# A change to a kernel

A Trainium2 kernel in Tile. Each change is traced through the code before it is run; then its result is given, and at the end why.

## The inputs

From the reference program:

~~~python
D_MODEL = 1024
BATCH = 1
SEQ = 512
DEPTH = 2
N_MIXERS = 2
N_GLA_LAYERS = (DEPTH + 1) // 2
N_SWA_LAYERS = DEPTH // 2
GLA_HEADS = 4
GLA_DK = D_MODEL // 2
GLA_DV = D_MODEL
GLA_HK = GLA_DK // GLA_HEADS
GLA_HV = GLA_DV // GLA_HEADS
GLA_GATE_RANK = 16
GLA_GATE_NORMALIZER = 16.0
GLA_CHUNK = 64
GLA_IN = 2 * GLA_DK + 2 * GLA_DV + GLA_GATE_RANK
SWA_HEAD_DIM = 64
SWA_Q_HEADS = D_MODEL // SWA_HEAD_DIM
SWA_GROUP = 8
SWA_KV_HEADS = SWA_Q_HEADS // SWA_GROUP
SWA_WINDOW = 128
SWA_BLOCK = SWA_WINDOW
SWA_IN = (SWA_Q_HEADS + 2 * SWA_KV_HEADS) * SWA_HEAD_DIM
D_FF = 4 * D_MODEL
NORM_EPS = 1e-6
DEPTH_2 = 1
CONV_CH = D_MODEL
CONV_WIDTH = 31
N_HEADS = 16
HEAD_DIM = 64
ATTN_DIM = N_HEADS * HEAD_DIM
DILATION_GROUPS = ((128, 1), (512, 4), (2048, 16))
ATTN_BLOCK = 128
D_FF_2 = 2816
FFN_CONV_WIDTH = 3
EPS = 1e-6
SPLITS = (2 * CONV_CH, 2 * CONV_CH + ATTN_DIM, 2 * CONV_CH + 2 * ATTN_DIM, 2 * CONV_CH + 3 * ATTN_DIM)
_drawn_inputs = setup_inputs
def setup_inputs(seed=0):
    out = dict(first_inputs(seed))
    for name, value in second_inputs(seed + 1).items():
        if name != "x":
            out[name + "_2"] = value
    return out
def setup_inputs(seed=0):
    import zlib
    import numpy as np
    out = dict(_drawn_inputs(seed))
    spreads = {}
    factors = {'gla_b_gate_up': 8.0,
     'swa_sinks': 7.848,
     'gate_b_2': 8.0,
     'conv_b_2': 8.0,
     'conv_norm_g_2': 3.541,
     'q_norm_g_2': 8.0,
     'k_norm_g_2': 8.0,
     'ffn_conv_b_2': 7.807}
    for name, (base, spread) in spreads.items():
        noise = np.random.default_rng([zlib.crc32(name.encode()), seed]).standard_normal(out[name].shape)
        drawn = base * np.exp(spread * noise) if base else spread * noise
        out[name] = __import__('jax').numpy.asarray(drawn.astype(out[name].dtype))
    for name, factor in factors.items():
        out[name] = (out[name] * factor).astype(out[name].dtype)
    return out
~~~

## The kernel

This version passes the check below. Parts that the changes do not touch are left out, as marked.

~~~python
# ... lines 1 to 5 stand in the diff
from concourse._compat import with_exitstack
F32 = mybir.dt.float32
F32R = mybir.dt.float32r
AF = mybir.ActivationFunctionType
ALU = mybir.AluOpType
AX = mybir.AxisListType
PSUM = bass.MemoryType.PSUM
P = 128
D = 1024
T = 512
NB = T // P
# ... lines 17 to 19 left out
FULL = (0, T)
HALVES = ((0, T // 2), (T // 2, T))
C_ID, C_UL, C_M, C_SWA, C_SEL, C_DIL, C_LNC = 0, 128, 384, 512, 768, 1024, 1536
# ... lines 23 to 28 left out
    same = (i // 64) == (j // 64)
# ... lines 30 to 45 left out
        self.chunks, self.run, self.ticks = chunks, run, ticks
class Task:
    def __init__(self, gen, rate):
        self.gen, self.rate, self.credit = gen, rate, 0.0
        self.done = False
    def step(self):
        try:
            next(self.gen)
        except StopIteration:
            self.done = True
    def drain(self):
# ... lines 57 to 63 stand in the diff
        def pool(name, bufs, **kw):
            return ctx.enter_context(tc.tile_pool(name=name, bufs=bufs, **kw))
        self.const = pool("const", 1)
        self.sml = pool("sml", 2)
        self.stage = pool("stage", self.N_ST)
        self.work = pool("work", self.N_T)
        self.halo = pool("halo", self.N_H)
# ... lines 71 to 73 left out
        self.items = []
        self.tasks = []
        self.pieces = deque()
        self.stages = deque()
        self.quota = 0.0
# ... lines 79 to 84 stand in the diff
    def t(self, pool, shape, tag, dt=F32, bufs=None):
        kw = {} if bufs is None else {"bufs": bufs}
        return pool.tile(shape, dt, tag=tag, name=self.name(tag), **kw)
    def w(self, dt=F32):
        return self.work.tile([P, T], dt, tag="w", name=self.name("w"))
    def small(self, n, tag):
        return self.t(self.sml, [P, n], tag)
    def pair(self):
        return (self.w(F32R), self.w(F32R))
    def acc(self):
        return self.t(self.mm, [P, T], "acc")
    def ps(self):
        return self.t(self.aux, [P, T], "aux")
# ... lines 98 to 103 stand in the diff
        for i, (w, k0, nk, c0) in enumerate(specs):
            at = 0
            while at < nk:
                kt = min(KU, nk - at)
                it.chunks.append((w, k0 + at * P, c0, kt, at, i))
                at += kt
        self.items.append(it)
        return it
    def plan(self):
        for it in self.items:
# ... lines 114 to 120 left out
    def stage_in(self):
        if not self.stages:
            return
        st = self.stages.popleft()
        w, k0, c0, kt, at, i = st["ch"]
# ... lines 126 to 128 left out
    def piece(self):
        it, st, a, b = self.pieces.popleft()
        w, k0, c0, kt, at, i = st["ch"]
        hi, lo = self.pair()
        n = (b - a) * 256
# ... lines 134 to 140 stand in the diff
        it.left -= 1
        if b == kt:
            self.stage_in()
    def pump(self, w=1.0):
        self.quota += w * self.per_tick
        while self.quota >= 1 and self.pieces and self.pieces[0][0] is self.next:
            self.quota -= 1
            self.piece()
    def task(self, gen, rate=1.0):
        t = Task(gen, rate)
        self.tasks.append(t)
        return t
    def tick(self, w=1.0):
        for t in list(self.tasks):
            t.credit += w * t.rate
            while t.credit >= 1 and not t.done:
                t.credit -= 1
                t.step()
        self.tasks = [t for t in self.tasks if not t.done]
    def go(self):
        for i, it in enumerate(self.items):
# ... lines 162 to 168 left out
    def mmF(self, ps, w, i, s, xs, seg, ks=range(8), first=True, last=True):
        a, b = seg
        todo = []
        c = slice(s * P, s * P + P)
        for k in ks:
# ... lines 174 to 180 stand in the diff
        for k in ks:
# ... lines 182 to 188 stand in the diff
        f = (seg[1] - seg[0]) / T * len(ks) / 8
        self.pump(f)
        evac(n, ps, seg)
        self.tick(f)
    def tileT(self, w, i, xs, b, evac, ks=range(8)):
        ps = self.acc()[:, :256]
        self.mmT(ps, w, i, xs, b, ks)
        f = 0.5 * len(ks) / 8
        self.pump(f)
        evac(b, ps)
        self.tick(f)
    def itemsF(self, w, c0, nt, xs, evac, k0=0, nk=8):
        for n in range(0, nt, 2):
            def run(wt, n=n):
# ... lines 203 to 239 stand in the diff
        self.nc.vector.tensor_scalar(out=v[:, :n], in0=src, scalar1=scale, scalar2=EPS, op0=ALU.mult, op1=ALU.add)
# ... lines 241 to 254 stand in the diff
    nc = B.nc
    const = B.const
    cst = const.tile([P, C_DIL], F32, tag="cst", name="cst")
    nc.sync.dma_start(out=cst[:, :P], in_=I["consts"][:, 0:P])
    B.ident = ident = cst[:, C_ID:C_ID + P]
    B.ones = const.tile([P, 1], F32, tag="ones", name="ones")
    nc.vector.memset(B.ones, 1.0)
    B.mhalf = const.tile([P, 32], F32, tag="mhalf", name="mhalf")
    nc.gpsimd.memset(B.mhalf, -0.5)
    xT = const.tile([P, 8, T], F32, tag="xT", name="xT")
    cols = {}
    def vec_group(items, tag, eng):
        st = B.w()
        at = 0
        for key, ap in items:
# ... lines 270 to 273 left out
        ps = B.ps()
# ... lines 275 to 277 left out
        for key, ap in items:
# ... lines 279 to 287 left out
    def params2():
# ... lines 289 to 292 left out
        fw = I["ffn_conv_w_2"][0].rearrange("k (t p) -> (k t) p", p=P)
        vec_group([("fwA", fw[0:88])], "vec5", nc.sync)
        vec_group([("fwB", fw[88:132])], "vec6", nc.sync)
    gcol = lambda name, l: cols[name][:, 8 * l:8 * l + 8]
# ... lines 297 to 330 stand in the diff
        ex, qk, vs, sgs = {}, {}, {}, {}
        def start_block(b):
            blk = slice(b * P, (b + 1) * P)
            ss = B.small(2, "xss")
            for hf in range(2):
                x = S["x"][b][hf]
                pt = B.ps()
                for j in range(4):
                    nc.tensor.transpose(pt[:, j * P:(j + 1) * P], x[:, j * P:(j + 1) * P], ident)
                nc.vector.tensor_copy(xT[:, hf * 4:hf * 4 + 4, blk], pt.rearrange("p (j q) -> p j q", j=4))
                for j in range(hf * 4, hf * 4 + 4):
                    hi, lo = xs[j]
                    split_scaled(hi[:, blk], lo[:, blk], xT[:, j, blk], gcol("mix_pre", 0)[:, j:j + 1])
            for hf in range(2):
                q = B.w()
                nc.scalar.activation(out=q, in_=S["x"][b][hf], func=AF.Square, accum_out=ss[:, hf:hf + 1])
            nc.vector.tensor_tensor(out=ss[:, 0:1], in0=ss[:, 0:1], in1=ss[:, 1:2], op=ALU.add)
            B.rsqrt(st["r"][:, b:b + 1], ss[:, 0:1], 1.0 / D, 1)
        def ev_v(h):
            def f(b, ps):
                if b == 0:
                    vs[h] = [B.w(), B.w()]
                nc.scalar.activation(out=vs[h][b // 2][:, (b % 2) * 256:(b % 2) * 256 + 256], in_=ps, func=AF.Copy, scale=st["r"][:, b:b + 1])
            return f
        def ev_g(h):
            def f(b, ps):
# ... lines 357 to 364 stand in the diff
                nc.gpsimd.tensor_tensor(out=sg, in0=th[:, :256], in1=S["gnb"], op=ALU.mult)
# ... lines 366 to 376 stand in the diff
            setup2()
            B.tileT(wt, 1, xs, NB - 1, ev_g(0))
            st["R"] = B.w()
            B.bc_sbuf(st["R"], st["r"], FULL)
            lw = {}
            hi, lo = S["lw"]
# ... lines 383 to 425 left out
                nc.gpsimd.tensor_tensor(out=x, in0=x, in1=st["R"], op=ALU.mult)
# ... lines 427 to 437 left out
        def ev_k(h0):
            def f(n, ps, seg):
                _, ki, ke, _ = ex[h0 + n]
# ... lines 441 to 443 left out
        def core(h):
# ... lines 445 to 464 left out
            def state(p):
                for e in range(2):
# ... lines 467 to 469 left out
                    rows = slice(64 * e, 64 * e + 64)
# ... lines 471 to 507 left out
            for e in range(2):
# ... lines 509 to 511 left out
                hl = B.pair()
                B.split(hl[0], hl[1], pt)
                o.append(hl)
        def setup():
# ... lines 516 to 532 left out
        def setup2():
# ... lines 534 to 536 left out
            hi, lo = [B.w(F32R), B.w(F32R)], [B.w(F32R), B.w(F32R)]
# ... lines 538 to 558 left out
        kk = ev_k(0)
# ... lines 560 to 568 left out
            k2(n, ps, seg)
            if n == 0:
                launch(2)
# ... lines 572 to 606 stand in the diff
            nb = (seg[1] - seg[0]) // P
            c = B.small(2, "c")
# ... lines 609 to 616 stand in the diff
        us = [[] for _ in range(NCH)]
        def ev_up(ch):
            def f(n, ps, seg):
# ... lines 620 to 622 left out
                hi, lo = us[ch][n]
# ... lines 624 to 634 left out
        def ev_down(n, ps, seg):
            yw = S["yw"][n]
# ... lines 637 to 641 left out
        def down(ch):
            for c in range(0, 8, 4):
                def run(wt, c=c):
                    for n in range(4):
                        B.tileF(wt, n // 2, n % 2, us[ch], c + n, ev_first if ch == 0 else ev_down, ks=range(4))
                B.add([(w_down, ch * 512, 4, c * P), (w_down, ch * 512, 4, c * P + 256)], run, 2)
        def ev_last(n, ps, seg):
# ... lines 649 to 657 stand in the diff
            r2, r4, c = B.small(2, "r2"), B.small(2, "r4"), B.small(2, "c")
            r = st["r"][:, a // P:b // P]
            nc.vector.tensor_tensor(out=r2, in0=r, in1=r, op=ALU.mult)
            nc.vector.tensor_tensor(out=r4, in0=r2, in1=r2, op=ALU.mult)
# ... lines 662 to 670 left out
        uu = []
        r0 = (NCH - 2) * 512
        def run(wt):
            uu.extend(us[NCH - 2] + us[NCH - 1])
            for n in range(4):
# ... lines 676 to 683 stand in the diff
            self.queue, self.mid, self.stop = deque(), [], False
        def gen(self):
            while True:
                for m in self.mid:
                    m[0] += 1
                if self.mid and self.mid[0][0] >= self.l1 + self.l2:
                    self.stages[2](*self.mid.pop(0)[1:])
                for m in self.mid:
                    if m[0] == self.l1:
                        m[2] = self.stages[1](*m[1:])
                if self.queue:
                    q = self.queue.popleft()
                    self.mid.append([0, q, self.stages[0](q)])
                elif not self.mid and self.stop:
                    return
                yield
    def swa(st, o, w, sinks):
        xs = st["xs"]
        S = {}
        po = {}
        def t0(a):
# ... lines 705 to 732 stand in the diff
            for e in range(2):
                for kk in range(2):
# ... lines 735 to 741 stand in the diff
                nc.scalar.activation(out=v2(pt), in_=v2(pq), func=AF.Copy)
            else:
                nc.scalar.activation(out=pt, in_=pq, func=AF.Copy)
            return pt
        def t2(a, pt):
# ... lines 747 to 758 left out
            if b == NB - 1:
                hl = B.pair()
                B.split(hl[0], hl[1], po[j])
                o.append(hl)
        pipe = Pipe((t0, t1, t2), 4, 3)
        def setup():
            S["bq8"] = B.t(B.sml, [P, 8], "bq8", bufs=1)
# ... lines 766 to 779 stand in the diff
            S["v"] = B.w()
# ... lines 781 to 812 stand in the diff
        S = {}
        cv, o, tha, mb, ms, cs = {}, [], {}, {}, [], []
        po = {}
        def setup():
# ... lines 817 to 830 left out
        def t0(a):
            hp, b, q, k, v = a
            n = (b + 1) * P
            if b == 0:
                S["bias"] = []
                for e in range(2):
                    slope = 2.0 ** (-8.0 * (2 * hp + e + 1) / 16)
                    t = B.w()
                    nc.scalar.activation(out=t, in_=S["dil"], func=AF.Copy, scale=-slope)
# ... lines 840 to 849 stand in the diff
                    out=s[e][:, :n], in0=pp[e][:, :n], in1=S["bias"][e][:, T - n:], scale=1.0, scalar=-3.0e38, op0=ALU.add, op1=ALU.max, accum_out=mx[:, e:e + 1])
            nc.vector.tensor_scalar(out=mx, in0=mx, scalar1=-1.0, scalar2=None, op0=ALU.mult)
            for e in range(2):
# ... lines 853 to 859 stand in the diff
            n = (b + 1) * P
            pt = []
            for e in range(2):
                pq = B.ps()
# ... lines 864 to 869 left out
        def t2(a, pt):
# ... lines 871 to 877 left out
            if b == NB - 1:
                hl = B.pair()
                B.split(hl[0], hl[1], po[hp])
                o.append(hl)
        pipe = Pipe((t0, t1, t2), 2, 1)
        def ev_qkv(g, i):
            def f(b, ps):
                if (g, i) not in S:
                    S[g, i] = [B.w(), B.w()]
                dst = S[g, i][b // 2][:, (b % 2) * 256:(b % 2) * 256 + 256]
                nc.scalar.activation(out=dst, in_=ps, func=AF.Copy, scale=st["r"][:, b:b + 1])
                if i:
                    if (g, "ss") not in S:
                        S[g, "ss"] = B.small(32, "qss")
                    q = B.w()
                    nc.scalar.activation(out=q[:, :256], in_=dst, func=AF.Square)
                    c = (i - 1) * 16 + b * 4
                    nc.vector.tensor_reduce(out=S[g, "ss"][:, c:c + 4], in_=q[:, :256].rearrange("p (h d) -> p h d", d=64), axis=AX.X, op=ALU.add)
                if i == 2 and b == NB - 1:
                    B.task(prep(g), 1.0)
            return f
        def prep(g):
# ... lines 900 to 902 left out
            tr = {}
            for i in (1, 2):
                for hf in range(2):
                    t = S[g, i][hf].rearrange("p (c d) -> p c d", d=64)
                    c = (i - 1) * 16 + hf * 8
                    nc.vector.tensor_tensor(out=t, in0=t, in1=rs[:, c:c + 8].unsqueeze(2).to_broadcast([P, 8, 64]), op=ALU.mult)
            yield
            for s in range(2):
                for i in (1, 2):
                    pq = B.ps()
# ... lines 913 to 921 stand in the diff
                S["task"] = B.task(pipe.gen(), 1.0)
        def ev_gate(n, ps, seg):
            th = S["th", n] = B.w()
            nc.vector.tensor_tensor(out=th, in0=ps, in1=st["R"], op=ALU.mult)
            nc.scalar.activation(out=th, in_=th, func=AF.Tanh, scale=0.5)
        def ev_val(n, ps, seg):
            th = S["th", n]
            a = B.t(B.halo, [P, T + 32], "halo")
            nc.vector.memset(a[:, 0:30], 0.0)
            nc.vector.tensor_tensor(out=a[:, 30:30 + T], in0=ps, in1=st["R"], op=ALU.mult)
            nc.vector.scalar_tensor_tensor(out=a[:, 30:30 + T], in0=th, scalar=1.0, in1=a[:, 30:30 + T], op0=ALU.add, op1=ALU.mult)
# ... lines 933 to 944 stand in the diff
                j, a = S["convs"].popleft()
                c = cv[j] = B.w()
                nc.scalar.activation(out=c, in_=a[:, 30:30 + T], func=AF.Identity, scale=cwt[:, 30, j:j + 1], bias=cols["conv_b_2"][:, j:j + 1])
                for k in range(30):
# ... lines 949 to 958 stand in the diff
            Rc = B.w()
            B.bc_sbuf(Rc, r, FULL)
            yield
            for j in range(8):
# ... lines 963 to 966 left out
                hl = B.pair()
# ... lines 968 to 973 left out
            nc.vector.tensor_tensor(out=t, in0=ps, in1=st["R"], op=ALU.mult)
# ... lines 975 to 977 left out
            nc.vector.tensor_tensor(out=t, in0=ps, in1=st["R"], op=ALU.mult)
# ... lines 979 to 981 left out
        def ev_ya(n, ps, seg):
            t = tha[n]
            nc.vector.scalar_tensor_tensor(out=t, in0=t, scalar=1.0, in1=ps, op0=ALU.add, op1=ALU.mult)
            nc.vector.scalar_tensor_tensor(out=t, in0=t, scalar=0.5, in1=mb[n], op0=ALU.mult, op1=ALU.add)
            hl = B.pair()
            B.split(hl[0], hl[1], t)
            ms.append(hl)
# ... lines 989 to 1000 stand in the diff
            B.rsqrt(nst["r"], B.tok_sum(nst["acc"], FULL), 1.0 / D, NB)
            yield
            nst["R"] = B.w()
            B.bc_sbuf(nst["R"], nst["r"], FULL)
        QKV = (4096, 2048, 3072)
# ... lines 1006 to 1013 stand in the diff
            if g:
                for i in range(3):
                    B.itemT(w, QKV[i] + 256 * g, xs, ev_qkv(g, i))
# ... lines 1017 to 1020 left out
        for n in range(0, 8, 2):
            def run(wt, n=n):
                for s in range(2):
                    B.tileF(wt, 0, s, xs, n + s, ev_gb)
                if n == 0:
                    pipe.stop = True
                    S["task"].drain()
                for s in range(2):
                    B.tileF(wt, 1, s, o, n + s, ev_yb)
                if n == 4:
                    S["conv"].drain()
# ... lines 1032 to 1034 left out
        def run_c(wt):
            S["cn"].drain()
# ... lines 1037 to 1042 left out
    def ffn2(st):
        xs = st["xs"]
        wu, wd = I["w_up_2"][0], I["w_down_2"][0]
        S = {}
# ... lines 1047 to 1061 left out
            nc.vector.tensor_tensor(out=y[:, 2:2 + T], in0=ps, in1=st["R"], op=ALU.mult)
# ... lines 1063 to 1072 left out
        def ev_val(n, ps, seg):
# ... lines 1074 to 1079 left out
            hl = B.pair()
# ... lines 1081 to 1086 left out
        def down(i0, n, last):
            for cp in range(2):
                def run(wt, cp=cp):
                    u = [us[i] for i in range(i0, i0 + n)]
                    for c in range(2):
                        def ev(b, ps, c=c):
                            o = xo[b][cp][:, c * 256:(c + 1) * 256]
                            nc.vector.tensor_tensor(out=o, in0=o, in1=ps, op=ALU.add)
                            if last:
                                cc = cp * 512 + c * 256
                                nc.sync.dma_start(out=out[0, b * P:(b + 1) * P, cc:cc + 256], in_=o)
# ... lines 1098 to 1100 left out
        chunks = [(0, 4), (4, 4), (8, 4), (12, 4), (16, 4), (20, 2)]
        for c, (i0, n) in enumerate(chunks):
            up(i0, n)
            if c:
                down(*chunks[c - 1], False)
# ... lines 1106 to 1121 stand in the diff
        params1()
        params2()
# ... lines 1124 to 1130 stand in the diff
    g_setup()
    setup1_at = b_setup1
    S1 = [x for x in B.items if x.chunks[0][2] == 4096 and x.chunks[0][0].tensor is I["w_in_2"].tensor][0]
    r0 = S1.run
    def run_b(wt):
# ... lines 1136 to 1165 left out
~~~

## The check

Each version is built for the chip and then run in the instruction-level simulator with its race detector on. The run must end, and the outputs must be finite and agree with the reference within bounds. A version can fail by a data race, a semaphore race, a deadlock, NaN or inf, wrong values, a read of memory that it has not written, or a refusal by the build. The simulator fills memory that was never written with NaN and refuses most reads of bytes that still belong to an earlier tile. Tile gives a tile its slot at its first write; tiles of one tag take their slots in the order in which the code first writes them, while other ready work may be reordered; a deadlock over slots is found when the kernel is built. The race detector takes semaphore waits and drains, with what follows from them, as order. Queue order serves between TensorE's matmuls and transposes, except in the row-tile case below; on another engine it does not order a compute instruction's write after an earlier compute instruction's read, whatever the distance. It also counts as data races, when nothing orders them, two engines on one PSUM bank and 32-partition quadrant, reads included; two matmuls from different row tiles of one tiling mode into one bank and quadrant; and two Pool instructions in which different Q7 cores both read or both write the same 16 partitions, the cores being counted from each operand's start partition. A wait on an engine's compute instruction covers its earlier compute instructions. Most reads of SBUF or PSUM bytes last written under another tensor's name are refused, padding included.

## Change 1, to the kernel above

~~~diff
--- before.py
+++ after.py
@@ -1,5 +1,5 @@
 from collections import deque
-from contextlib import ExitStack
+from contextlib import ExitStack, nullcontext
 import concourse.bass as bass
 import concourse.tile as tile
 from concourse import mybir
@@ -57,7 +57,10 @@
         while not self.done:
             self.step()
 class Body:
-    N_T, N_ST, N_H = 73, 4, 4
+    URGENT = 300
+    EARLY = 200
+    PW = ((2, 0), (0, 2))
+    N_T, N_ST, N_H = 72, 4, 5
     def __init__(self, ctx, tc):
         self.tc, self.nc = tc, tc.nc
         self.n = 0
@@ -79,6 +82,9 @@
         self.per_tick = 0.0
         self.lo_pat = [self.nc.vector]
         self.lo_i = 0
+        self.strict = False
+        self.steps = []
+        self.waiting = deque()
     def name(self, s):
         self.n += 1
         return f"{s}_{self.n}"
@@ -98,6 +104,21 @@
     def split(self, hi, lo, src, eng=None):
         self.nc.scalar.activation(out=hi, in_=src, func=AF.Copy)
         (eng or self.nc.vector).tensor_tensor(out=lo, in0=src, in1=hi.bitcast(F32), op=ALU.subtract)
+    def stack(self, h, l):
+        t = self.w(F32R)
+        self.move((t[64:, :], h[64:, :]), (t[:64, :], l[64:, :]), (h[64:, :], l[:64, :]))
+        return h, t
+    def twice(self, h):
+        t = self.w(F32R)
+        self.move((t[:64, :], h[64:, :]), (t[64:, :], h[64:, :]), (h[64:, :], h[:64, :]))
+        return h, t
+    def move(self, *pairs):
+        for o, i in pairs:
+            self.nc.sync.dma_start(out=o.bitcast(F32), in_=i.bitcast(F32))
+    def scores(self, ps, q, e, blk, kh, kl, k0, n):
+        c, r = slice(blk * P, blk * P + P), slice(64 * e, 64 * e + 64)
+        self.nc.tensor.matmul(ps, lhsT=q[e][:, c], rhs=kh[e][:, k0:k0 + n], start=True, stop=False)
+        self.nc.tensor.matmul(ps, lhsT=q[e][r, c], rhs=kl[r, k0:k0 + n], start=False, stop=True)
     def add(self, specs, run, ticks):
         it = Item([], run, ticks)
         it.w, it.own = {}, False
@@ -134,7 +155,8 @@
         eng = self.lo_pat[self.lo_i % len(self.lo_pat)]
         self.lo_i += 1
         src = st["t"][:, a:b, :].rearrange("p t n -> p (t n)")
-        self.split(hi[:, :n], lo[:, :n], src, eng)
+        with self.tc.high_priority(self.EARLY):
+            self.split(hi[:, :n], lo[:, :n], src, eng)
         for k in range(a, b):
             s = slice((k - a) * 256, (k - a + 1) * 256)
             it.w[at + k, i] = (hi[:, s], lo[:, s])
@@ -174,7 +196,30 @@
             (wh, wl), (xh, xl) = w[k, i], xs[k]
             todo += [(wh[:, c], xh[:, a:b]), (wl[:, c], xh[:, a:b]), (wh[:, c], xl[:, a:b])]
         for n, (l, r) in enumerate(todo):
-            self.nc.tensor.matmul(ps, lhsT=l, rhs=r, start=first and n == 0, stop=last and n == len(todo) - 1)
+            i = self.nc.tensor.matmul(ps, lhsT=l, rhs=r, start=first and n == 0, stop=last and n == len(todo) - 1)
+            if n == 0:
+                self.lead(i)
+            if n == len(todo) // 2 - 1:
+                self.step()
+        self.step()
+    def mmPair(self, h, w, i, xs, seg, ks):
+        a, b = seg
+        todo = []
+        c = [slice(s * P, s * P + P) for s in range(2)]
+        for k in ks:
+            (wh, wl), (xh, xl) = w[k, i], xs[k]
+            for s in range(2):
+                todo += [(s, wh[:, c[s]], xh[:, a:b]), (s, wl[:, c[s]], xh[:, a:b])]
+        for k in ks:
+            (wh, wl), (xh, xl) = w[k, i], xs[k]
+            for s in range(2):
+                todo += [(s, wh[:, c[s]], xl[:, a:b])]
+        for n, (s, l, r) in enumerate(todo):
+            i = self.nc.tensor.matmul(h[s], lhsT=l, rhs=r, start=n == 2 * s, stop=n >= len(todo) - 2)
+            if n == 0:
+                self.lead(i)
+            if n % 12 == 11:
+                self.step()
     def mmT(self, ps, w, i, xs, blk, ks=range(8)):
         todo = []
         s = slice(blk * P, blk * P + P)
@@ -182,7 +227,34 @@
             (wh, wl), (xh, xl) = w[k, i], xs[k]
             todo += [(xh[:, s], wh), (xh[:, s], wl), (xl[:, s], wh)]
         for n, (l, r) in enumerate(todo):
-            self.nc.tensor.matmul(ps, lhsT=l, rhs=r, start=n == 0, stop=n == len(todo) - 1)
+            i = self.nc.tensor.matmul(ps, lhsT=l, rhs=r, start=n == 0, stop=n == len(todo) - 1)
+            if n == 0:
+                self.lead(i)
+            if n == len(todo) // 2 - 1:
+                self.step()
+        self.step()
+    def lead(self, i):
+        if self.strict:
+            self.tc.keep_in_program_order(i)
+    def urgent(self):
+        return self.tc.high_priority(self.URGENT) if self.strict else nullcontext()
+    def when(self, st, seg, f):
+        self.waiting.append((lambda: st is None or seg in st["ready"], f))
+        self.check()
+    def check(self):
+        while self.waiting and self.waiting[0][0]():
+            with self.urgent():
+                self.waiting.popleft()[1]()
+    def flush(self):
+        while self.waiting:
+            self.step()
+    def step(self):
+        for t in list(self.steps):
+            t.step()
+        self.steps = [t for t in self.steps if not t.done]
+        self.check()
+    def soon(self, gen):
+        self.steps.append(Task(gen, 1.0))
     def tileF(self, w, i, s, xs, n, evac, seg=FULL, ks=range(8)):
         ps = self.acc()[:, :seg[1] - seg[0]]
         self.mmF(ps, w, i, s, xs, seg, ks)
@@ -203,37 +275,56 @@
                 for s in range(2):
                     self.tileF(wt, 0, s, xs, n + s, evac, ks=range(nk))
             self.add([(w, k0, nk, c0 + n * P)], run, 2 * nk / 8)
-    def itemHalves(self, specs, xs, evac, after=None, nk=8):
+    def itemHalves(self, specs, xs, evac, after=None, nk=8, opens=False, st=None):
         def run(wt):
             for seg in HALVES:
                 for i in range(len(specs)):
-                    for s in range(2):
-                        self.tileF(wt, i, s, xs, 2 * i + s, evac, seg, range(nk))
+                    if i == 0 and not opens:
+                        h = [self.acc()[:, :256] for _ in range(2)]
+                        self.mmPair(h, wt, i, xs, seg, range(nk))
+                    else:
+                        ps = self.acc()
+                        h = [ps[:, s * 256:s * 256 + 256] for s in range(2)]
+                        for s in range(2):
+                            self.mmF(h[s], wt, i, s, xs, seg, range(nk))
+                    self.pump(nk / 8 * self.PW[not opens][seg != HALVES[0]])
+                    def ev(i=i, h=h, seg=seg):
+                        for s in range(2):
+                            evac(2 * i + s, h[s], seg)
+                    self.when(st, seg, ev)
+                    self.tick(nk / 8)
                 if after is not None:
-                    after(seg)
+                    self.when(st, seg, lambda seg=seg: after(seg))
+                self.strict = True
+            self.flush()
+            self.strict = opens
         self.add(specs, run, 2 * len(specs) * nk / 8)
     def itemT(self, w, c0, xs, evac):
         def run(wt):
             for b in range(NB):
                 self.tileT(wt, 0, xs, b, evac)
         self.add([(w, 0, 8, c0)], run, 2)
-    def sq_add(self, acc, j, src, seg, bias=None):
+    def sq_add(self, acc, key, src, seg, bias=None, eng=None):
         nc = self.nc
         a, b = seg
         kw = {} if bias is None else {"bias": bias}
-        if j == 0 or j == 7:
-            nc.scalar.activation(out=acc[j // 7][:, a:b], in_=src, func=AF.Square, **kw)
+        if key not in acc:
+            acc[key] = [self.w(), set()]
+        t, begun = acc[key]
+        if seg not in begun and FULL not in begun:
+            begun.add(seg)
+            nc.scalar.activation(out=t[:, a:b], in_=src, func=AF.Square, **kw)
         else:
-            s = self.w()
+            s = self.t(self.halo, [P, T + 32], "halo")
             nc.scalar.activation(out=s[:, :b - a], in_=src, func=AF.Square, **kw)
-            nc.gpsimd.tensor_tensor(out=acc[0][:, a:b], in0=acc[0][:, a:b], in1=s[:, :b - a], op=ALU.add)
+            (eng or nc.gpsimd).tensor_tensor(out=t[:, a:b], in0=t[:, a:b], in1=s[:, :b - a], op=ALU.add)
     def tok_sum(self, acc, seg):
         a, b = seg
         ps = self.ps()
         nb = (b - a) // P
         for i in range(nb):
-            for n, t in enumerate(acc):
-                self.nc.tensor.matmul(ps[:, i:i + 1], lhsT=t[:, a + i * P:a + (i + 1) * P], rhs=self.ones, start=n == 0, stop=n == len(acc) - 1)
+            for n, (t, _) in enumerate(acc.values()):
+                self.lead(self.nc.tensor.matmul(ps[:, i:i + 1], lhsT=t[:, a + i * P:a + (i + 1) * P], rhs=self.ones, start=n == 0, stop=n == len(acc) - 1))
         return ps[:, :nb]
     def rsqrt(self, out, src, scale, n):
         v = self.small(32, "rsv")
@@ -241,14 +332,14 @@
         self.nc.gpsimd.tensor_tensor(out=out, in0=v[:, :n], in1=self.mhalf[:, :n], op=ALU.pow)
     def bcast(self, ps, r, nb):
         for i in range(nb):
-            self.nc.tensor.matmul(ps[:, i * P:(i + 1) * P], lhsT=r[:, i:i + 1].to_broadcast([P, P]), rhs=self.ident, start=True, stop=True)
+            self.lead(self.nc.tensor.matmul(ps[:, i * P:(i + 1) * P], lhsT=r[:, i:i + 1].to_broadcast([P, P]), rhs=self.ident, start=True, stop=True))
     def bc_sbuf(self, R, r, seg):
         a, b = seg
         ps = self.ps()
         self.bcast(ps, r[:, a // P:b // P], (b - a) // P)
         self.nc.scalar.activation(out=R[:, a:b], in_=ps[:, :b - a], func=AF.Copy)
     def state(self):
-        return {"xs": [], "c": {}}
+        return {"xs": [], "ready": set()}
 @with_exitstack
 def body(ctx: ExitStack, tc: tile.TileContext, I: dict, out: bass.AP):
     B = Body(ctx, tc)
@@ -297,34 +388,46 @@
     def split_scaled(hi, lo, src, g):
         nc.scalar.activation(out=hi, in_=src, func=AF.Copy, scale=g)
         nc.vector.scalar_tensor_tensor(out=lo, in0=src, scalar=g, in1=hi.bitcast(F32), op0=ALU.mult, op1=ALU.subtract)
+    SL = {HALVES[0]: (0, 1, 9, 2), HALVES[1]: (1, 2, 4, 2)}
     def closing(st, yw, acc, coef, post_g, next_g, seg, want_R):
         a, b = seg
         nb = (b - a) // P
+        for _ in range(SL[seg][0]):
+            yield
         c = coef(B.tok_sum(acc, seg), seg)
-        yield
+        for _ in range(SL[seg][1]):
+            yield
         pc = B.ps()
         B.bcast(pc, c, nb)
         if not st["xs"]:
             st["xs"] += [B.pair() for _ in range(8)]
-            st["acc"] = (B.w(), B.w())
+            st["acc"] = {}
             st["r"] = B.small(NB, "r")
         for j in range(8):
-            d = B.w()
+            d = B.t(B.halo, [P, T + 32], "halo")
             nc.vector.scalar_tensor_tensor(out=d[:, :b - a], in0=yw[j][:, a:b], scalar=post_g()[:, j:j + 1], in1=pc[:, :b - a], op0=ALU.mult, op1=ALU.mult)
             (nc.vector if j % 2 else nc.gpsimd).tensor_tensor(out=xT[:, j, a:b], in0=xT[:, j, a:b], in1=d[:, :b - a], op=ALU.add)
+            nc.scalar.activation(out=st["xs"][j][0][:, a:b], in_=xT[:, j, a:b], func=AF.Copy, scale=next_g()[:, j:j + 1])
         for j in range(8):
             hi, lo = st["xs"][j]
-            split_scaled(hi[:, a:b], lo[:, a:b], xT[:, j, a:b], next_g()[:, j:j + 1])
-        for j in range(8):
-            B.sq_add(st["acc"], j, xT[:, j, a:b], seg)
-        for _ in range(1 if want_R else 8):
-            yield
-        B.rsqrt(st["r"][:, a // P:b // P], B.tok_sum(st["acc"], seg), 1.0 / D, nb)
-        if want_R:
-            yield
-            if "R" not in st:
-                st["R"] = B.w()
-            B.bc_sbuf(st["R"], st["r"], seg)
+            nc.vector.scalar_tensor_tensor(out=lo[:, a:b], in0=xT[:, j, a:b], scalar=next_g()[:, j:j + 1], in1=hi.bitcast(F32)[:, a:b], op0=ALU.mult, op1=ALU.subtract)
+        def norm():
+            for _ in range(SL[seg][2] if want_R else 16):
+                yield
+            for j in range(8):
+                B.sq_add(st["acc"], j % 2 if want_R else 0, xT[:, j, a:b], seg, None, nc.vector if want_R and j % 2 else None)
+            for _ in range(1):
+                yield
+            ts = B.tok_sum(st["acc"], seg)
+            B.rsqrt(st["r"][:, a // P:b // P], ts, 1.0 / D, nb)
+            for _ in range(SL[seg][3]):
+                yield
+            if want_R:
+                if "R" not in st:
+                    st["R"] = B.w()
+                B.bc_sbuf(st["R"], st["r"], seg)
+            st["ready"].add(seg)
+        yield from norm()
     def gla(st, o, w, w_gu, b_gu, g_norm):
         xs = st["xs"]
         S = {}
@@ -357,8 +460,6 @@
                 if b == 0:
                     sgs[h] = [B.w(), B.w()]
                 sg = sgs[h][b // 2][:, (b % 2) * 256:(b % 2) * 256 + 256]
-                if b == 0 and h == 0:
-                    pass
                 th = B.w()
                 nc.scalar.activation(out=th[:, :256], in_=ps, func=AF.Tanh, scale=S["rh"][:, b:b + 1])
                 nc.vector.scalar_tensor_tensor(out=th[:, :256], in0=th[:, :256], scalar=1.0, in1=ps, op0=ALU.add, op1=ALU.mult)
@@ -366,11 +467,11 @@
             return f
         def run0(wt):
             for b in range(NB):
-                start_block(b)
-                nc.vector.tensor_scalar(out=S["rh"][:, b:b + 1], in0=st["r"][:, b:b + 1], scalar1=0.5, scalar2=None, op0=ALU.mult)
                 if b < 2:
                     for _ in range(4):
                         B.piece()
+                start_block(b)
+                nc.vector.tensor_scalar(out=S["rh"][:, b:b + 1], in0=st["r"][:, b:b + 1], scalar1=0.5, scalar2=None, op0=ALU.mult)
                 B.tileT(wt, 0, xs, b, ev_v(0))
                 if b:
                     B.tileT(wt, 1, xs, b - 1, ev_g(0))
@@ -572,35 +673,30 @@
         B.itemsF(w, 768, 2, xs, k23)
         B.itemT(w, 1024 + 768, xs, ev_v(3))
         B.itemT(w, 2048 + 768, xs, with_launch(ev_g(3), 3, 3))
-        return setup, setup2, lambda: [S[h].drain() for h in range(3)], lambda: S[3].drain()
-    def out_proj(w, o, most, rest, n_most, bias, post_g, next_g, st, want_R):
+        return setup, setup2, lambda n: [S[h].drain() for h in range(n // 2)]
+    def out_proj(w, o, need, cuts, bias, post_g, next_g, st, want_R):
         S = {}
         def evac(n, ps, seg):
             a, b = seg
             bb = None if bias is None else bias()[:, n:n + 1]
             if n == 0:
                 S["yw"] = [B.w() for _ in range(8)]
-                S["acc"] = (B.w(), B.w())
+                S["acc"] = {}
             if bias is None:
                 nc.scalar.activation(out=S["yw"][n][:, a:b], in_=ps, func=AF.Copy)
             else:
                 nc.scalar.activation(out=S["yw"][n][:, a:b], in_=ps, func=AF.Identity, bias=bb)
-            B.sq_add(S["acc"], n, ps, seg, bb)
+            B.sq_add(S["acc"], int(n == 7), ps, seg, bb, nc.vector if n == 6 else None)
         def run(wt):
-            most()
-            pss = []
-            for n in range(3):
-                ps = B.acc()
-                B.mmF(ps, wt, n // 2, n % 2, o, FULL, range(n_most), last=False)
-                B.pump(n_most / 8)
-                B.tick(n_most / 8)
-                pss.append(ps)
-            rest()
-            for n in range(3):
-                B.mmF(pss[n], wt, n // 2, n % 2, o, FULL, range(n_most, 8), first=False)
-                B.pump(1 - n_most / 8)
-                evac(n, pss[n], FULL)
-                B.tick(1 - n_most / 8)
+            pss = [B.acc() for _ in range(3)]
+            for a, b in zip((0,) + cuts, cuts + (8,)):
+                need(b)
+                for n in range(3):
+                    B.mmF(pss[n], wt, n // 2, n % 2, o, FULL, range(a, b), first=a == 0, last=b == 8)
+                    B.pump((b - a) / 8)
+                    if b == 8:
+                        evac(n, pss[n], FULL)
+                    B.tick((b - a) / 8)
             B.tileF(wt, 1, 1, o, 3, evac)
         B.add([(w, 0, 8, 0), (w, 0, 8, 256)], run, 4)
         def coef(ps, seg):
@@ -609,8 +705,8 @@
             B.rsqrt(c[:, :nb], ps, 1.0 / D, nb)
             return c
         def after(seg):
-            S["t"] = B.task(closing(st, S["yw"], S["acc"], coef, post_g, next_g, seg, want_R), 2.0)
-        B.itemHalves([(w, 0, 8, 512), (w, 0, 8, 768)], o, lambda n, ps, seg: evac(n + 4, ps, seg), after)
+            B.soon(closing(st, S["yw"], S["acc"], coef, post_g, next_g, seg, want_R))
+        B.itemHalves([(w, 0, 8, 512), (w, 0, 8, 768)], o, lambda n, ps, seg: evac(n + 4, ps, seg), after, opens=True)
     def mlp(st, w_up, w_down, post_g, next_g, nst, want_R):
         S = {}
         NCH = 8
@@ -649,9 +745,9 @@
             a, b = seg
             yw = S["yw"][n][:, a:b]
             if n == 0:
-                S["acc"] = (B.w(), B.w())
+                S["acc"] = {}
             nc.vector.tensor_tensor(out=yw, in0=yw, in1=ps, op=ALU.add)
-            B.sq_add(S["acc"], n, yw, seg)
+            B.sq_add(S["acc"], int(n == 7), yw, seg, None, nc.vector if n == 6 else None)
         def coef(ps, seg):
             a, b = seg
             nb = (b - a) // P
@@ -676,8 +772,8 @@
                 B.tileF(wt, n // 2, n % 2, uu, n, ev_last)
         B.add([(w_down, r0, 8, 0), (w_down, r0, 8, 256)], run, 4)
         def after(seg):
-            B.task(closing(nst, S["yw"], S["acc"], coef, post_g, next_g, seg, want_R), 2.0)
-        B.itemHalves([(w_down, r0, 8, 512), (w_down, r0, 8, 768)], uu, lambda n, ps, seg: ev_last(n + 4, ps, seg), after)
+            B.soon(closing(nst, S["yw"], S["acc"], coef, post_g, next_g, seg, want_R))
+        B.itemHalves([(w_down, r0, 8, 512), (w_down, r0, 8, 768)], uu, lambda n, ps, seg: ev_last(n + 4, ps, seg), after, opens=True)
     class Pipe:
         def __init__(self, stages, l1, l2):
             self.stages, self.l1, self.l2 = stages, l1, l2
@@ -705,28 +801,26 @@
             j, b, q = a
             g = j // 4
             lo = 0 if b else 128
-            s = B.w()
-            mx, sm, es = B.t(B.sml, [P, 2], "amx", bufs=4), B.t(B.sml, [P, 2], "asm", bufs=4), B.t(B.sml, [P, 2], "aes", bufs=4)
-            pp = [B.ps(), B.ps()]
+            s = [B.w(), B.w()]
+            mx, sm = B.t(B.sml, [P, 2], "amx", bufs=4), B.t(B.sml, [P, 2], "asm", bufs=4)
+            pp = B.ps()
             for e in range(2):
-                rows = slice(64 * e, 64 * e + 64)
-                nc.tensor.matmul(pp[e][:, lo:256], lhsT=q[rows, b * P:(b + 1) * P], rhs=S["kd"][g][rows, (b - 1) * P + lo:(b + 1) * P], start=True, stop=True)
+                nc.gpsimd.tensor_copy(s[e][:, 256:257], S["nsk"][:, 2 * j + e:2 * j + e + 1])
+                B.scores(pp[:, e * 256:e * 256 + 256], q, e, b, S["kd"][g], S["kl"][g], max(b - 1, 0) * P, 256)
             for e in range(2):
                 nc.vector.tensor_tensor_reduce(
-                    out=s[:, e * 256 + lo:e * 256 + 256], in0=pp[e][:, lo:256], in1=cst[:, C_SWA + lo:C_SWA + 256],
-                    scale=1.0, scalar=S["snk"][:, 2 * j + e:2 * j + e + 1], op0=ALU.add, op1=ALU.max, accum_out=mx[:, e:e + 1])
-            nc.vector.tensor_tensor(out=es, in0=S["snk"][:, 2 * j:2 * j + 2], in1=mx, op=ALU.subtract)
-            nc.vector.tensor_scalar(out=mx, in0=mx, scalar1=-1.0, scalar2=None, op0=ALU.mult)
+                    out=s[e][:, lo:256], in0=pp[:, e * 256:e * 256 + 256 - lo], in1=cst[:, C_SWA + lo:C_SWA + 256],
+                    scale=-1.0, scalar=S["nsk"][:, 2 * j + e:2 * j + e + 1], op0=ALU.add, op1=ALU.min, accum_out=mx[:, e:e + 1])
             for e in range(2):
-                c = slice(e * 256 + lo, e * 256 + 256)
-                nc.scalar.activation(out=s[:, c], in_=s[:, c], func=AF.Exp, bias=mx[:, e:e + 1], accum_out=sm[:, e:e + 1])
-            nc.scalar.activation(out=es, in_=es, func=AF.Exp)
-            nc.vector.tensor_tensor(out=sm, in0=sm, in1=es, op=ALU.add)
+                nc.scalar.activation(out=s[e][:, lo:257], in_=s[e][:, lo:257], func=AF.Exp, scale=-1.0, bias=mx[:, e:e + 1], accum_out=sm[:, e:e + 1])
             nc.vector.reciprocal(out=sm, in_=sm)
             for e in range(2):
-                c = slice(e * 256 + lo, e * 256 + 256)
-                nc.vector.tensor_scalar(out=s[:, c], in0=s[:, c], scalar1=sm[:, e:e + 1], scalar2=None, op0=ALU.mult)
+                if NRM[e]:
+                    nc.scalar.activation(out=s[e][:, lo:256], in_=s[e][:, lo:256], func=AF.Copy, scale=sm[:, e:e + 1])
+                else:
+                    nc.vector.tensor_scalar(out=s[e][:, lo:256], in0=s[e][:, lo:256], scalar1=sm[:, e:e + 1], scalar2=None, op0=ALU.mult)
             return s
+        NRM = (0, 0)
         def t1(a, s):
             j, b, q = a
             pq = B.ps()
@@ -735,7 +829,7 @@
                     if b == 0 and kk == 0:
                         continue
                     c = slice(e * 256 + kk * P, e * 256 + kk * P + P)
-                    nc.tensor.transpose(pq[:, c], s[:, c], ident)
+                    nc.tensor.transpose(pq[:, c], s[e][:, kk * P:kk * P + P], ident)
             pt = B.w()
             if b == 0:
                 v2 = lambda t: t.rearrange("p (e k q) -> p e k q", e=2, k=2)[:, :, 1, :]
@@ -766,14 +860,17 @@
             nc.vector.tensor_scalar(out=S["bq8"], in0=cols["swa_b_in"][:, 0:8], scalar1=0.125, scalar2=None, op0=ALU.mult)
             S["snk"] = B.t(B.sml, [P, 16], "snk", bufs=1)
             nc.sync.dma_start(out=S["snk"], in_=sinks.partition_broadcast(P))
+            S["nsk"] = B.t(B.sml, [P, 16], "nsk", bufs=1)
+            nc.vector.tensor_scalar(out=S["nsk"], in0=S["snk"], scalar1=-1.0, scalar2=None, op0=ALU.mult)
         def ready():
-            S["kd"] = []
+            S["kd"], S["kl"] = [], []
             for g in range(2):
                 ps = B.ps()
                 nc.tensor.matmul(ps, lhsT=cst[:, C_SEL + g * P:C_SEL + (g + 1) * P], rhs=S["kT"], start=True, stop=True)
-                t = B.w()
-                nc.scalar.activation(out=t, in_=ps, func=AF.Copy)
-                S["kd"].append(t)
+                kh, kl = B.pair()
+                B.split(kh, kl, ps)
+                S["kd"].append((kh, kh))
+                S["kl"].append(kl)
             pv = B.ps()
             for b in range(NB):
                 nc.tensor.transpose(pv[:, b * P:(b + 1) * P], S["vT"][:, b * P:(b + 1) * P], ident)
@@ -781,32 +878,36 @@
             nc.vector.tensor_copy(S["v"], pv)
             for j in range(2):
                 pipe.queue.extend((j, b, S["q", j]) for b in range(NB))
-            S["task"] = B.task(pipe.gen(), 4.0)
+            S["task"] = B.task(pipe.gen(), 3.0)
         def ev(n, ps, seg):
             a, b = seg
             key = ["kT", "vT", ("q", 0), ("q", 1)][n] if n < 4 else ("q", n - 2)
             if key not in S:
-                S[key] = B.w()
-            t = S[key][:, a:b]
-            nc.vector.tensor_tensor(out=t, in0=ps, in1=st["R"][:, a:b], op=ALU.mult)
+                S[key] = B.w() if n < 2 else B.pair()
+            t = S[key][:, a:b] if n < 2 else B.w()[:, :b - a]
             if n < 2:
+                nc.vector.tensor_tensor(out=t, in0=ps, in1=st["R"][:, a:b], op=ALU.mult)
                 nc.scalar.activation(out=t, in_=t, func=AF.Identity, bias=cols["swa_b_in"][:, 8 + n:9 + n])
             else:
-                nc.scalar.activation(out=t, in_=t, func=AF.Identity, scale=0.125, bias=S["bq8"][:, n - 2:n - 1])
+                bq = S["bq8"][:, n - 2:n - 1]
+                h, l = S[key][0][:, a:b], S[key][1][:, a:b]
+                nc.vector.scalar_tensor_tensor(out=t, in0=ps, scalar=0.125, in1=st["R"][:, a:b], op0=ALU.mult, op1=ALU.mult)
+                nc.scalar.activation(out=h, in_=t, func=AF.Identity, bias=bq)
+                nc.vector.scalar_tensor_tensor(out=l, in0=t, scalar=bq, in1=h.bitcast(F32), op0=ALU.add, op1=ALU.subtract)
+                if b == T:
+                    S[key] = B.stack(*S[key])
             if n >= 4:
                 pipe.queue.extend((n - 2, b_, S[key]) for b_ in range(NB))
         def after(seg):
             if seg[1] == T:
                 ready()
-        B.itemHalves([(w, 0, 8, 1024), (w, 0, 8, 0)], xs, ev, after)
+        B.itemHalves([(w, 0, 8, 1024), (w, 0, 8, 0)], xs, ev, after, st=st)
         B.itemsF(w, 256, 6, xs, lambda n, ps, seg: ev(n + 4, ps, seg))
-        def most():
-            while len(o) < 6:
+        def need(n):
+            pipe.stop = n == 8
+            while len(o) < n:
                 S["task"].step()
-        def rest():
-            pipe.stop = True
-            S["task"].drain()
-        return setup, most, rest
+        return setup, need
     def block2(st, nst):
         xs = st["xs"]
         w = I["w_in_2"][0]
@@ -840,10 +941,14 @@
                     nc.gpsimd.tensor_tensor(out=t, in0=t, in1=S["lnc"], op=ALU.add)
                     S["bias"].append(t)
             mx, sm = B.t(B.sml, [P, 2], "amx", bufs=4), B.t(B.sml, [P, 2], "asm", bufs=4)
-            pp = [B.ps(), B.ps()]
+            m = max(n, 256)
+            if b < 2:
+                pp = B.ps()
+                pp = [pp[:, :256], pp[:, 256:]]
+            else:
+                pp = [B.ps(), B.ps()]
             for e in range(2):
-                rows = slice(64 * e, 64 * e + 64)
-                nc.tensor.matmul(pp[e][:, :n], lhsT=q[rows, b * P:(b + 1) * P], rhs=k[rows, :n], start=True, stop=True)
+                B.scores(pp[e][:, :m], q, e, b, k[:2], k[2], 0, m)
             s = [B.w(), B.w()]
             for e in range(2):
                 nc.vector.tensor_tensor_reduce(
@@ -853,7 +958,7 @@
                 nc.scalar.activation(out=s[e][:, :n], in_=s[e][:, :n], func=AF.Exp, bias=mx[:, e:e + 1], accum_out=sm[:, e:e + 1])
             nc.vector.reciprocal(out=sm, in_=sm)
             for e in range(2):
-                nc.vector.tensor_scalar(out=s[e][:, :n], in0=s[e][:, :n], scalar1=sm[:, e:e + 1], scalar2=None, op0=ALU.mult)
+                nc.scalar.activation(out=s[e][:, :n], in_=s[e][:, :n], func=AF.Copy, scale=sm[:, e:e + 1])
             return s
         def t1(a, s):
             b = a[1]
@@ -913,9 +1018,9 @@
                     for b in range(NB):
                         c = (b % 2) * 256 + s * P
                         nc.tensor.transpose(pq[:, b * P:(b + 1) * P], S[g, i][b // 2][:, c:c + P], ident)
-                    t = B.w()
-                    nc.scalar.activation(out=t, in_=pq, func=AF.Copy, scale=S["qkg"][:, i - 1:i])
-                    tr[i] = t
+                    hl = B.pair()
+                    split_scaled(hl[0], hl[1], pq, S["qkg"][:, i - 1:i])
+                    tr[i] = B.stack(*hl) if i == 1 else B.twice(hl[0]) + (hl[1],)
                 pipe.queue.extend((2 * g + s, b, tr[1], tr[2], S[g, 0]) for b in range(NB))
                 yield
             if g == 0:
@@ -933,12 +1038,12 @@
             S["convs"].append((n, a))
             if n == 0:
                 S["conv"] = B.task(conv(), S_CONV)
-        S_CONV = 1.0
+        S_CONV = 1.1
         S["convs"] = deque()
         S["cdone"] = 0
         def conv():
             cwt = S["cwt"]
-            S["cacc"] = (B.w(), B.w())
+            S["cacc"] = {}
             while S["cdone"] < 8:
                 while not S["convs"]:
                     yield
@@ -949,10 +1054,9 @@
                     nc.vector.scalar_tensor_tensor(out=c, in0=a[:, k:k + T], scalar=cwt[:, k, j:j + 1], in1=c, op0=ALU.mult, op1=ALU.add)
                     if k % 5 == 4:
                         yield
-                B.sq_add(S["cacc"], j, c, FULL)
+                B.sq_add(S["cacc"], 0, c, FULL)
                 S["cdone"] += 1
         def conv_norm():
-            r = B.small(NB, "r2")
             r = B.t(B.sml, [P, NB], "cr", bufs=1)
             B.rsqrt(r, B.tok_sum(S["cacc"], FULL), 1.0 / D, NB)
             yield
@@ -989,12 +1093,12 @@
         def ev_out(n, ps, seg):
             if n == 0:
                 nst["xs"] += [B.pair() for _ in range(8)]
-                nst["acc"] = (B.w(), B.w())
+                nst["acc"] = {}
                 nst["r"] = B.small(NB, "r")
             nc.vector.scalar_tensor_tensor(out=xT[:, n, :], in0=ps, scalar=0.5, in1=xT[:, n, :], op0=ALU.mult, op1=ALU.add)
             hi, lo = nst["xs"][n]
             split_scaled(hi, lo, xT[:, n, :], cols["norm2_g_2"][:, n:n + 1])
-            B.sq_add(nst["acc"], n, xT[:, n, :], FULL)
+            B.sq_add(nst["acc"], n // 4, xT[:, n, :], FULL)
             if n == 7:
                 B.task(norm_end(), 2.0)
         def norm_end():
@@ -1006,8 +1110,18 @@
         def run0(wt):
             for b0 in (0, 2):
                 for i in range(2):
+                    ps = B.acc()
                     for b in (b0, b0 + 1):
-                        B.tileT(wt, i, xs, b, ev_qkv(0, i))
+                        B.mmT(ps[:, (b % 2) * 256:(b % 2) * 256 + 256], wt, i, xs, b)
+                        B.pump(0.5)
+                    def ev(i=i, ps=ps, b0=b0):
+                        for b in (b0, b0 + 1):
+                            ev_qkv(0, i)(b, ps[:, (b % 2) * 256:(b % 2) * 256 + 256])
+                    B.when(st, HALVES[b0 // 2], ev)
+                    B.tick(1.0)
+                B.strict = True
+            B.flush()
+            B.strict = False
         B.add([(w, 0, 8, QKV[0]), (w, 0, 8, QKV[1])], run0, 4)
         B.itemT(w, QKV[2], xs, ev_qkv(0, 2))
         for g in range(4):
@@ -1106,16 +1220,15 @@
         down(*chunks[-1], True)
     sts = [B.state() for _ in range(6)]
     o1, o2 = [], []
-    g_setup, g_setup2, most, rest = gla(sts[0], o1, I["gla_w_in"][0], I["gla_w_gate_up"][0], I["gla_b_gate_up"][0], I["gla_g_norm"][0])
+    g_setup, g_setup2, need = gla(sts[0], o1, I["gla_w_in"][0], I["gla_w_gate_up"][0], I["gla_b_gate_up"][0], I["gla_g_norm"][0])
     post = lambda n, l: (lambda: gcol(n, l))
-    out_proj(I["gla_w_out"][0], o1, most, rest, 6, None, post("ln_mix_post", 0), post("ln_mlp_pre", 0), sts[1], False)
+    out_proj(I["gla_w_out"][0], o1, need, (6,), None, post("ln_mix_post", 0), post("ln_mlp_pre", 0), sts[1], False)
     mlp(sts[1], I["mlp_w_up"][0], I["mlp_w_down"][0], post("ln_mlp_post", 0), post("mix_pre", 1), sts[2], True)
-    s_setup, most, rest = swa(sts[2], o2, I["swa_w_in"][0], I["swa_sinks"][0])
-    out_proj(I["swa_w_out"][0], o2, most, rest, 6, lambda: cols["swa_b_out"], post("ln_mix_post", 1), post("ln_mlp_pre", 1), sts[3], False)
+    s_setup, need = swa(sts[2], o2, I["swa_w_in"][0], I["swa_sinks"][0])
+    out_proj(I["swa_w_out"][0], o2, need, (4, 6), lambda: cols["swa_b_out"], post("ln_mix_post", 1), post("ln_mlp_pre", 1), sts[3], False)
     mlp(sts[3], I["mlp_w_up"][1], I["mlp_w_down"][1], post("ln_mlp_post", 1), lambda: cols["norm1_g_2"], sts[4], True)
     b_setup, b_setup1 = block2(sts[4], sts[5])
     ffn2(sts[5])
-    it = {}
     first = B.items[0].run
     def run_first(wt):
         first(wt)
@@ -1124,7 +1237,6 @@
         s_setup()
         b_setup()
     B.items[0].run = run_first
-    k = next(i for i, x in enumerate(B.items) if x.chunks and x.chunks[0][0] is None) if False else None
     B.items[0].own = True
     B.items[0].lo = B.items[1].lo = [nc.gpsimd]
     B.plan()
~~~

### Trace

1. Hunks in order.
- Imports `nullcontext`. `N_T` 73→72, `N_H` 4→5. `strict`, `steps` and `waiting` are new.
- `stack`, `twice`, `move` and `scores` are new: SBUF DMAs plus two-matmul scores.
- `piece` splits at raised priority. `mmF`/`mmT` gain `lead` and `step`; `mmPair` uses two `acc` banks.
- `itemHalves` defers evacuation through `when`. `sq_add` is keyed, its scratch from tag `halo`. `tok_sum`/`bcast` gain `lead`.
- `closing` is re-paced by `SL`, adding `ready`.
- gla moves `piece()`; `out_proj` takes `need`/`cuts`; mlp uses dict accumulators.
- swa: sink as column 256 of `s[e]`, negated scores, f32r q/k pairs.
- block2: same score form, shared bank for b<2, ScalarE normalise, deferred `run0`.

2. Space. Work loses 2048 B and halo gains 544·4 = 2176 B. `aes` goes (4 slots, 32 B each padded, 128 B) and `nsk` comes (64 B). Net is about +64 B. The total cannot be formed because several tiles of these pools are left out; the growth is small.

3. Does `stack` build the right operand? `(t[64:], h[64:]), (t[:64], l[64:]), (h[64:], l[:64])` leaves h = [h0; l0] and t = [l1; h1]. The third copy overwrites bytes the first reads; Tile tracks that WAR. `scores` multiplies all 128 rows by `kh` holding the head's k twice (h·kh + l·kh), then rows 64e: h0 in h, h1 in t, times `kl[r]`. That is hi·hi + lo·hi + hi·lo. `twice` gives [h0;h0] and [h1;h1], with `lo` untouched for `kl`. For swa, `C_SEL` duplicates k and `(kh, kh)` serves both heads. Operands are written before use: `stack` runs at `b == T`, and `ready()` is queued after that `ev`.

4. DMA legality. `out=o.bitcast(F32), in_=i.bitcast(F32)` on the sync queue: the Trainium skill's DMA page makes a float32r destination always a cast, and casts SWDGE only. Both ends are bitcast, so nothing casts.

5. Row tiles in one bank. swa writes e=0 to columns 0:256 and e=1 to 256:512 of one `pp`: full0, row tile 0, full1, row tile 64. Are row tiles 0 and 64 of the 64-row mode adjacent? No: between them stands `rhs=kh[e][:, k0:k0 + n]` on 128 rows, which shares array rows with each, so neither neighbouring pair is two row tiles of one mode and queue order chains through it. Could the scheduler put full1 before row0? Same-bank TensorE pairs are kept in queue order. full1's `start=True` clears the bank's written-bits, per the skill's PSUM page, but not the data, and head 0's group has ended. In block2, b=0,1 repeat this; b=2,3 use separate banks.

6. Softmax ranges. b=0: lo=128, k0=0, n=256; scores fill 256 columns and the reduction reads `pp[:, e*256 : e*256+128]`, keys 0..127, against mask 128:256. b=1: k0=0. b=3: k0=256, keys 256..511. `s` is written at lo:256 and, by Pool, at 256:257; Exp reads `lo:257`, all written. With scale −1 and op min from −sink, mx = −max, so exp(−s+mx) = exp(score−max), and the sink column joins the sum. This takes scale as acting after op0, the natural form of the instruction. Transposes read `kk*P` blocks, skipping the unwritten first at b=0. block2: m=256 at b=0 while the reduction reads `:n`, 128.

7. `mmPair` flags. With 8 k tiles, 32+16 = 48 entries; start at n=0 (s=0) and n=2 (s=1), both first for their bank; stop at 46 and 47. Correct. In the other branch both halves share one bank sequentially, each group finished before the next start.

8. Deferred evacuation: can a strict lead matmul wait for a bank whose evacuation needs a later matmul? Closing of half 0 has `SL` (0,1,9,2). Step 1 does coef, step 2 bcast and xs, steps 2–10 the nine yields, step 11 squares, step 12 `tok_sum`, step 14 `bc_sbuf` and ready. The opening item's second half gives 4·2 = 8 steps. Next, swa: `mmPair` gives 4 (step 12), then i=1 s=0 gives two, reaching 14, and i=0 is evacuated there. So at most three `acc` banks are held, the number `out_proj` already holds.

9. Half 1, (1,2,4,2): coef at 2, bcast and xs at 4, ready at 11. `mmPair` of half 0 runs its steps 1–4, i=1 steps 5–8; then half 1's `mmPair` reads xs already emitted, and ready comes at its third step. Two banks are held, then freed. block2 `run0` has two steps per `mmT`, four per i: half 0 reaches 14 in i=1's first block, half 1 step 11 in b0=2, i=0. Again closed. `flush` finds its queue already served.

10. `sq_add` keys. `out_proj`: n=0 begins key 0 with FULL; n=4..6 add; n=7 begins key 1 per half, each before `tok_sum` reads that half. closing with want_R: j=0 and j=1 begin keys 0 and 1 for each half. conv uses key 0 FULL; `n // 4` gives two FULL keys. No unwritten column is read.

11. `need`. gla: `need(6)` drains heads 0–2, `need(8)` 0–3. swa: cuts (4,6), `len(o) < n`, with `pipe.stop` set at 8; the last pair is appended at j=7, b=3, before the generator ends, so the loop ends. mmF over range(4,6) reads only o[4], o[5].

12. Slots. q now holds two lasting tiles per pair instead of one, k four instead of two, s two, in 72 slots; accumulators and scratch leave the work pool. A rough swa peak: xs 16, R 1, k/v 5, q 16, weights 16, s 8, pt 3, o beyond, while xs and old q free. It is tight, but no cycle is shown. Halo: conv's scratch follows already emitted reads of its `a`, and conv j+1 does not need that scratch, so order alone makes no cycle. Lines setting the PSUM buffer counts are left out.

13. Weighing. No certain fault follows from the printed lines. The likeliest failures would be a slot deadlock with 72 work tiles, then a row-tile conflict in the shared `pp`. The riskiest new access is that shared bank, closed by the full-row `rhs=kh[e][:, k0:k0 + n]` matmul between the row tiles. The forecast is a pass.

Verdict before the run: it passes the check (chance of passing: 70 in 100).

### Result

The version failed with a data race.

~~~text
PsumBankConflict: PSUM bank conflict (core 0): PE WRITE(aux_1283_6268) and the earlier PE WRITE(aux_1283_6268) both use PSUM bank 3, partitions 0-31, and nothing orders them: the earlier instruction is PE instruction #3473 and engine PE is only synchronized with PE instructions through #3441. PSUM collision: two Tensor Engine matmuls from different row tiles (stationary operands at SBUF partitions 0 and 64, tiling mode 64x128) write the same PSUM bank quadrant (partitions 0-127 and 0-127) without ordering. The PE array runs different row tiles of one tiling mode concurrently; on trn2 this is NRT error 1004 (PSUM_COLLISION) at 4 or more fp32 columns per matmul and silently wrong sums at 1-2 columns.
Prior Instruction I-6271 :  PE Matmult wait:S[DVE_49]>=625 out=[dt.float32@aux_1283_6268_set:[[512, 128], [1, 256]]] in=[dt.float32r@w_1263_6203_set:[[512, 64], [1, 256]], dt.float32r@w_1235_6037_set:[[512, 64], [1, 128]]] start_tensor_calc=False stop_tensor_calc=True tile_size=(64, 128) tile_position=(0, 0) 
Current Instruction I-6274 :  PE Matmult out=[dt.float32@aux_1283_6268_set+256:[[512, 128], [1, 256]]] in=[dt.float32r@w_1263_6203_set+32768:[[512, 64], [1, 256]], dt.float32r@w_1258_6188_set+32768:[[512, 64], [1, 128]]] start_tensor_calc=False stop_tensor_calc=True tile_size=(64, 128) tile_position=(64, 0)  update:S[PE_49]+=10
~~~

## Trying a fix

Step 5 of the trace took the 128-row matmul as a link that orders the row tiles; the message denies it. Both PE writes are in `aux_1283_6268`, bank 3: I-6271 from row tile 0 into columns 0:256, then I-6274 from row tile 64 at +256. These are the second matmuls of `scores` for e=0 and e=1, `lhsT=q[e][r, c]`, in mode 64x128. Queue order does not serve across row tiles, and the full-row matmul between them supplies no wait: PE is synchronized only through #3441, the current instruction being #3473. swa's single `pp = B.ps()` set this off; the earlier kernel had one tile per head. block2 repeats the slip for `b < 2`. Either a completion wait or separate banks can be supplied. Separate tiles suffice and keep the two-matmul scores and their operands.

~~~diff
--- before.py
+++ after.py
@@ -804,11 +804,11 @@
             s = [B.w(), B.w()]
             mx, sm = B.t(B.sml, [P, 2], "amx", bufs=4), B.t(B.sml, [P, 2], "asm", bufs=4)
-            pp = B.ps()
+            pp = [B.ps(), B.ps()]
             for e in range(2):
                 nc.gpsimd.tensor_copy(s[e][:, 256:257], S["nsk"][:, 2 * j + e:2 * j + e + 1])
-                B.scores(pp[:, e * 256:e * 256 + 256], q, e, b, S["kd"][g], S["kl"][g], max(b - 1, 0) * P, 256)
+                B.scores(pp[e][:, :256], q, e, b, S["kd"][g], S["kl"][g], max(b - 1, 0) * P, 256)
             for e in range(2):
                 nc.vector.tensor_tensor_reduce(
-                    out=s[e][:, lo:256], in0=pp[:, e * 256:e * 256 + 256 - lo], in1=cst[:, C_SWA + lo:C_SWA + 256],
+                    out=s[e][:, lo:256], in0=pp[e][:, :256 - lo], in1=cst[:, C_SWA + lo:C_SWA + 256],
                     scale=-1.0, scalar=S["nsk"][:, 2 * j + e:2 * j + e + 1], op0=ALU.add, op1=ALU.min, accum_out=mx[:, e:e + 1])
             for e in range(2):
@@ -943,9 +943,5 @@
             mx, sm = B.t(B.sml, [P, 2], "amx", bufs=4), B.t(B.sml, [P, 2], "asm", bufs=4)
             m = max(n, 256)
-            if b < 2:
-                pp = B.ps()
-                pp = [pp[:, :256], pp[:, 256:]]
-            else:
-                pp = [B.ps(), B.ps()]
+            pp = [B.ps(), B.ps()]
             for e in range(2):
                 B.scores(pp[e][:, :m], q, e, b, k[:2], k[2], 0, m)
~~~

Each head's group now has its own live PSUM tile, hence its own bank, so row tiles 0 and 64 never meet in one. A slot is reused only after the VectorE reduction has read it, which brings a semaphore wait. No SBUF is added, and two `aux` tiles per step are what the earlier kernel and block2's b=2,3 already take. What remains is a second fault that the race hid, such as wrong values from the negated softmax or another race; a pass is more likely. Chance of passing: 77 in 100.

The patched version passed the check.

The pass confirms that one PSUM tile per head removes the reported conflict, and the patched version was not run on a chip. The patch cures the fault and gives up the shared bank in swa and, for `b < 2`, in block2, whose hunk no run tested alone. "the current instruction being #3473" is false: the message says "the earlier instruction is PE instruction #3473".

## Why change 1 failed

The check excepts row tiles from the queue order that serves between TensorE instructions, and the Trainium skill's PSUM page names the same hazard. Before the change, `pp = [B.ps(), B.ps()]` kept the two heads' row tiles in separate banks. That page gives error 1004 for such writes; whether a full-row matmul between them keeps them apart on a chip is unclear and was not run.

The trace in hindsight. Step 5 reached the place and closed it wrongly: "queue order chains through it". It assumed that a full-row matmul sharing array rows with both neighbours orders one row tile after the other. The check text excepts row tiles from queue order without asking that they be adjacent, and the PSUM page leaves synchronisation between row tiles writing one bank to software. In print, `r = slice(64 * e, 64 * e + 64)` beside a single `pp = B.ps()`, with no semaphore between the heads, was enough.

Its "b=0,1 repeat this" for block2 rests on the same assumption, through `pp = [pp[:, :256], pp[:, 256:]]`; that site was not reported in the failing run.

Step 13 again names the full-row matmul as the closing line, so it fails with step 5. Step 12 is wrong that the accumulators leave the work pool: `acc[key] = [self.w(), set()]` still takes each from it, and only the scratch moved to `halo`. That slip had no part in the failure. The slot deadlock that step 13 ranked first did not occur: the patched version leaves `N_T` at 72 and passes. The recounted step totals 8, 12, 14 and 11 and the 48 entries of `mmPair` hold.

To carry over. When a change packs two results into one PSUM bank, list the start row and row count of every matmul writing it; writes from two different row tiles of one tiling mode into one 32-partition quadrant of that bank need an order beyond queue order, and a full-row matmul between them is not one for this checker.
